# A change to a kernel

A Trainium2 kernel in raw Bass. Each change is traced through the code before it is run; then its result is given, and at the end why.

## The inputs

From the reference program:

~~~python
D_MODEL = 1024
BATCH = 1
SEQ = 512
DEPTH = 1
MLA_HEADS = 8
MLA_NOPE = 64
MLA_ROPE = 32
MLA_QK = MLA_NOPE + MLA_ROPE
MLA_V = 64
Q_LORA = 256
KV_LORA = 128
ROPE_THETA = 10000.0
Q_BLOCK = 128
RWKV_HEADS = 8
RWKV_HEAD = 64
RWKV_WIDTH = RWKV_HEADS * RWKV_HEAD
DECAY_LORA = 64
AAA_LORA = 64
GATE_LORA = 128
RWKV_SLAB = 3 * RWKV_WIDTH + DECAY_LORA + AAA_LORA + GATE_LORA
GN_EPS = 64e-5
IN_SIZES = (Q_LORA, KV_LORA, MLA_ROPE, RWKV_SLAB, D_MODEL, D_MODEL)
D_IN = sum(IN_SIZES)
N_EXPERTS = 32
TOP_K = 4
D_FF = D_MODEL
SWIGLU_LIMIT = 7.0
SWIGLU_ALPHA = 1.702
EXPERT_BLOCK = 128
NORM_EPS = 1e-6
kernel_name = 'hybrid_mla_rwkv7_moe_adaln'
~~~

The reference program's inputs, by name, type and shape:

~~~text
x: float32 [1, 512, 1024]
c: float32 [1, 1024]
positions: int32 [1, 512]
ada_w: float32 [1, 1024, 6144]
ada_b: float32 [1, 6144]
norm_mix_w: float32 [1, 1024]
norm_ffn_w: float32 [1, 1024]
w_in: float32 [1, 1024, 4256]
q_a_norm_w: float32 [1, 256]
w_q_up: float32 [1, 256, 768]
kv_a_norm_w: float32 [1, 128]
w_kv_up: float32 [1, 128, 1024]
q_norm_w: float32 [1, 96]
k_norm_w: float32 [1, 96]
w_o_mla: float32 [1, 512, 1024]
rwkv_mu: float32 [1, 1792]
rwkv_w0: float32 [1, 512]
rwkv_w2: float32 [1, 64, 512]
rwkv_a0: float32 [1, 512]
rwkv_a2: float32 [1, 64, 512]
rwkv_g2: float32 [1, 128, 512]
rwkv_k_k: float32 [1, 512]
rwkv_k_a: float32 [1, 512]
rwkv_r_k: float32 [1, 8, 64]
rwkv_ln_w: float32 [1, 512]
rwkv_ln_b: float32 [1, 512]
rwkv_w_o: float32 [1, 512, 1024]
w_out: float32 [1, 1024, 1024]
w_router: float32 [1, 1024, 32]
b_router: float32 [1, 32]
w_gate_up: float32 [1, 32, 1024, 2048]
b_gate_up: float32 [1, 32, 2048]
w_down: float32 [1, 32, 1024, 1024]
b_down: float32 [1, 32, 1024]
~~~

## The kernel

This version passes the check below. Parts that the changes do not touch are left out, as marked.

~~~python
import math
from contextlib import ExitStack
import concourse.bass as bass
from concourse import mybir
F32 = mybir.dt.float32
F32R = mybir.dt.float32r
BF16 = mybir.dt.bfloat16
I32 = mybir.dt.int32
U32 = mybir.dt.uint32
ALU = mybir.AluOpType
ACT = mybir.ActivationFunctionType
AX_X = mybir.AxisListType.X
P = 128
SEQ, D = 512, 1024
SBUF_END = 229344
NT, KD = SEQ // P, D // P
HEADS, NOPE, ROPE, DV = 8, 64, 32, 64
QK = NOPE + ROPE
HALF = ROPE // 2
Q_LORA, KV_LORA = 256, 128
WIDTH = 512
FT = WIDTH // P
# ... lines 23 to 28 left out
N_EXP, TOP_K, D_FF = 32, 4, 1024
# ... lines 30 to 33 left out
TURN_PARTS = (6.28125, 0.0019340515136718750, 6.283185307179586 - 6.28125 - 0.0019340515136718750)
JOBS = 64
# ... lines 36 to 42 stand in the diff
                  ("a0", 4), ("k_k", 4), ("k_a", 4), ("r_k", 4), ("ln_w", 4), ("ln_b", 4)):
    ROWS[_name] = (_n, _k)
    _n += _k
N_ROWS = _n
class Steps:
    def __init__(self, sem, names):
        self.sem, self.value, self.count = sem, {n: i + 1 for i, n in enumerate(names)}, 0
# ... lines 50 to 54 left out
    def at(self, name):
        return self.sem, self.value[name]
def names(fmt, n):
    return [fmt.format(i) for i in range(n)]
class Space:
    def __init__(self, nc, ctx, a):
        self.nc, self.ctx, self.a = nc, ctx, a
    def sb(self, ctx, **shapes):
        return [ctx.enter_context(self.nc.sbuf_tensor(f"sb_{name}", shape, dt)) for name, (shape, dt) in shapes.items()]
    def sem(self, ctx, name):
        return ctx.enter_context(self.nc.semaphore(name))
    def steps(self, ctx, name, order):
        return Steps(self.sem(ctx, name), order)
    def col(self, name, i=0):
        return self.cols[:, ROWS[name][0] + i:ROWS[name][0] + i + 1]
# ... lines 70 to 80 left out
LO, RKV, MLA, OA, OB, GA, GB, WOUT, N_CHUNKS = 0, 1, 4, 5, 6, 7, 9, 11, 13
# ... lines 82 to 88 left out
    chunk, at = (OA, OB)[j // KD], slice(P * (j % KD), P * (j % KD) + P)
    return slot(g, chunk)[:, :, at], g.o_hi[:, j % O_AHEAD, :, :], low_slot(g, chunk)[:, :, at]
def branch_hi(g, sc, j):
    raw, hi, _ = branch_piece(g, j)
    return sc.copy(hi, raw)
def branch_lo(g, ve, j):
    raw, hi, lo = branch_piece(g, j)
# ... lines 96 to 110 left out
        mm = te.matmul(out[STRIP * c:STRIP * c + STRIP, :], g.cond[:, k, :], w[:, 512 * c:512 * c + 512], start=(k == 0), stop=(k == KD - 1))
    return mm
STRIP = 32
# ... lines 114 to 125 left out
        vec = g.steps(ctx, "a_vec", ["rows", "zero", "cols", "cond", "rstd", "mod", "w_hi", "mcol", "gain"]
                      + [x for k in ks for x in [f"hx{k}"] + ([f"w_lo{k // 2}"] if k % 2 else [])])
        act = g.steps(ctx, "a_act", ["sig", "sq0", "sq1", "sq2", "sq3", "std"] + names("xn{}", NT) + names("h{}", KD))
        pe = g.steps(ctx, "a_pe", ["rows"] + names("k{}", 6) + names("t{}", HALF_K) + ["k6", "k7", "mcol"] + names("t{}", KD)[HALF_K:])
        ps = g.ps
# ... lines 131 to 287 left out
    for base in (0, -64):
        select(g.eye64[:, :], [[-1, 64]], ALU.not_equal, 1.0, base, 1)
    def copy_chunks(dst, src):
        for at in (slice(0, 64), slice(64, P)):
            step(pool.tensor_copy(dst[at, :], src[at, at]))
    whole = g.causal[:, :]
# ... lines 294 to 362 left out
        vec = g.steps(ctx, "b_vec", names("hl{}", KD) + ["not_mu", "w0", "w1", "w2", "l0", "l1"] + [x for i in f4 for x in (f"r{i}", f"w{i + 3}")] + ["late0"]
                      + [x for i in f4 for x in [f"k{i}", f"kk0{i}"] + ([f"w{i + 7}"])] + ["late1", "gain2"] + decay_names(0) + decay_names(1)
                      + ["nm", "rn", "w11", "v0"] + names("kk{}", 4) + forms(0) + ["wm"] + forms(1) + ["v1"] + decay_names(2) + forms(2) + ["v2", "v3"]
                      + decay_names(3) + forms(3) + names("bv{}", 4))
        block = ctx.enter_context(nc.Block())
        bank = {n: g.ps[j % BANKS] for j, n in enumerate(outs)}
# ... lines 369 to 644 left out
def phase_rwkv(nc, g):
    with ExitStack() as ctx:
        fts, pair = range(FT), range(2)
        UNITS = 2 * NT
# ... lines 649 to 652 left out
        (g.tok, g.square) = g.sb(ctx, tok=([P, 2, NT, 4, P], F32), square=([P, 2, SEQ], F32))
# ... lines 654 to 665 left out
        order = [f"gm{f}{r}" for r in pair for f in fts] + [f"tm{f}{t}" for t in range(NT) for f in fts] + names("tr{}", FT)
# ... lines 667 to 708 left out
        vec = g.steps(ctx, "c_vec", vec_names)
        block = ctx.enter_context(nc.Block())
        ps = g.ps
# ... lines 712 to 1062 left out
        prob = g.qk[:, 0, :, :].rearrange("p h n -> p (h n)").rearrange("p (a n) -> p a n", n=SEQ)
        cols_in = g.sem(ctx, "norm_cols_in")
        groups = [(t, h, n) for t, n in enumerate((4, 2, 1, 1)) for h in range(0, HEADS, n)]
        ts, units = range(NT), range(len(groups))
# ... lines 1067 to 1078 left out
        vec = g.steps(ctx, "d_vec", ["ones"] + names("yn{}", FT)
                      + [x for t in ts for x in [f"{n}{t}" for n in ("red", "c1_", "s2_", "c2_", "s1_", "o1_", "o2_", "rk", "k0_", "k1_", "kr_")]
                         + ([f"tq{t - 1}0", f"tq{t - 1}1", f"fr{t - 1}", f"fs{t - 1}"] if 0 < t < NT - 1 else []) + [f"rq{t}"]]
                      + ["mx0", "ng0", "mx1", "ng1", "tq30", "tq31", "fr2", "fs2", "fr3", "fs3"]
                      + [x for u in units for x in ([f"ov{u - 3}"] if u >= 3 else []) + ([f"mx{u}", f"ng{u}"] if u >= 2 else []) + ([f"rs{u - 1}"] if u else [])
                         + ([f"wl{AHEAD_AT.index(u - 1)}"] if u - 1 in AHEAD_AT else [])] + [f"rs{len(units) - 1}", f"ov{len(units) - 3}", f"ov{len(units) - 2}", f"ov{len(units) - 1}"])
# ... lines 1085 to 1095 left out
        ps = g.ps
        last = len(units) - 1
# ... lines 1098 to 1354 left out
        ks, ts = range(KD), range(NT)
# ... lines 1356 to 1358 left out
        through = [f"g{x}{2 * i + 1}" for x in "ab" for i in range(4)] + [f"w3{n}" for n in range(4)]
        pe = g.steps(ctx, "e_pe", tiles)
        js, fs = range(2 * KD), range(FT)
# ... lines 1362 to 1366 left out
        both = [x for i in ks[:-1] for x in ((f"gb{i}", f"m{i}") + ((f"p{6 + i // 2}",) if i % 2 else ()))] + ["s0", "gb7", "m7"]
        evens = [x for n in range(4) for t in ts for x in ([f"w{t}{n}", f"x_w{t}{n}"] + (["p11"] if (t, n) == (0, 2) else []))]
        vec = g.steps(ctx, "e_vec", names("ol{}", FT) + [f"wl{O_AHEAD}"] + names("yl{}", FT) + [x for j in js[O_AHEAD + 1:KD + O_AHEAD] for x in [f"wl{j}"] + ([f"p{j // 4 - 1}"] if j in (6, 10) else [])]
                      + [x for i in ks for x in [f"ob{i}"] + ([f"wl{KD + O_AHEAD + i}"] if O_AHEAD + i < KD else [])]
                      + [x for i in range(4) for x in (f"ga{2 * i}", f"ga{2 * i + 1}", f"p{i + 2}")] + both + names("s{}", 8)[1:] + ["p9", "p10"] + evens)
        block = ctx.enter_context(nc.Block())
        bank = {n: g.ps[(j + 4) % 8] for j, n in enumerate(tiles)}
# ... lines 1374 to 1593 left out
class Turns:
    def __init__(self, sem, order):
        self.sem, self.place, self.n, self.done, self.led = sem, {s: i + 1 for i, s in enumerate(order)}, len(order), 0, 0
# ... lines 1597 to 1601 left out
    def first(self, name):
# ... lines 1603 to 1606 left out
    def again(self):
        self.done = 0
    def at(self, name, turn):
        return self.sem, self.n * turn + (self.n + self.place[name])
    def before(self, name, turn):
        return self.sem, self.n * turn + self.place[name]
G, CAP = 3, 96
SLOTS, UP, DOWN = 12, 8, 4
SPARE = SLOTS - UP
BLOCKS = SEQ // CAP + 1
def load_up(g, sp, s, e, k):
    src = g.a["w_gate_up"][0][e, P * k:P * k + P, :]
    sp.dma_start(g.w_raw[:, s, :], src.rearrange("a p n -> p (a n)")).then_inc(g.raw_in[s], 16)
def load_down(g, sp, s, e, q, sem):
    src = g.a["w_down"][0][e, 2 * P * q:2 * P * q + 2 * P, :]
# ... lines 1622 to 1625 left out
    po.indirect_dma_start(out=g.x_slot[0:CAP, :], out_offset=None, in_=g.h2_rows[:, :], in_offset=bass.IndirectOffsetOnAxis(ap=at, axis=0),
                          bounds_check=SEQ - 1, oob_is_err=False).then_inc(g.x_in, 16)
def add_rows(g, po, at, sem):
    po.indirect_dma_start(out=g.out[0], out_offset=bass.IndirectOffsetOnAxis(ap=at, axis=0), in_=g.y[0:CAP, :], in_offset=None,
                          bounds_check=SEQ - 1, oob_is_err=False, compute_op=ALU.add).then_inc(sem, 16)
def phase_route(nc, g):
    with ExitStack() as ctx:
        area = g.w_raw[:, UP:SLOTS, :].rearrange("p a n -> p (a n)")
        h2 = area[:, 0:NT * D].rearrange("p (t d) -> p t d", t=NT)
        xT = area[:, NT * D:2 * NT * D].rearrange("p (k n) -> p k n", k=KD)
        (g.route_rows, g.top_i, g.slot_i, g.job_i, g.in_slot, g.in_job, g.in_prob, g.prob_hi, g.prob_lo, g.mask, g.ones_b, g.later_b,
# ... lines 1637 to 1642 stand in the diff
        wide_bias = g.bias[0:N_EXP, :, :].rearrange("p s n -> p (s n)")
        narrow_bias = g.bias[N_EXP:2 * N_EXP, 0, :]
        mask, block_sum, mask_one = g.mask, g.block_sum, rows[:, 256:384].rearrange("p (t e) -> p t e", t=NT)
        choice = rows[:, 512:1024].rearrange("p (t k e) -> p t k e", t=NT, k=TOP_K)
        chosen = rows[:, 1024:1536].rearrange("p (t k e) -> p t k e", t=NT, k=TOP_K)
        placed = rows[:, 1536:2048].rearrange("p (t k e) -> p t k e", t=NT, k=TOP_K)
        whole, part = (rows[:, 2048 + 128 * i:2176 + 128 * i].rearrange("p (t e) -> p t e", t=NT) for i in range(2))
        weight = g.weight
# ... lines 1651 to 1657 stand in the diff
        neg, total, inv = rows[:, 2776:2780], rows[:, 2780:2784], rows[:, 2784:2788]
        ex = rows[:, 2788:2804].rearrange("p (t k) -> p t k", t=NT)
        place, slot_f, job_f = (rows[:, 2804 + 16 * i:2820 + 16 * i] for i in range(3))
# ... lines 1661 to 1674 stand in the diff
        ps = g.ps
        @block.sync
        def _(sp):
            sp.dma_start(wide_bias, g.a["b_gate_up"][0][:, 0:512 * G]).then_inc(bias_in, 16)
            sp.dma_start(narrow_bias, g.a["b_gate_up"][0][:, 512 * G:]).then_inc(bias_in, 16)
            for t in ts:
                sp.dma_start(g.b_down[N_EXP * t:N_EXP * t + N_EXP, :], g.a["b_down"][0]).then_inc(down_in, 16)
# ... lines 1682 to 1685 left out
            sp.dma_start(g.bias_rows[:, 0:512 * G], wide_bias).then_inc(g.bias_out, 16)
            sp.dma_start(g.bias_rows[:, 512 * G:], narrow_bias).then_inc(g.bias_out, 16)
            sp.wait_ge(down_in, 16 * NT)
            sp.wait_ge(g.h2_out, 16 * NT)
            sp.wait_ge(*pe.at("lgT"))
            for k in ks[:4]:
# ... lines 1692 to 1697 stand in the diff
            po.wait_ge(*pool.at("x_slot"))
            po.wait_ge(g.h2_out, 16 * NT)
            po.wait_ge(*vec.at("tok"))
            gather_rows(g, po, g.row_of[0:CAP, 0:1])
            po.tensor_tensor(chosen, choice, wide(g.prob[:, :, :]), ALU.mult).then_inc(*pool("chosen"))
            po.wait_ge(*pool.at("chosen"))
            po.tensor_tensor(weight[:, :, :], chosen[:, :, 0, :], chosen[:, :, 1, :], ALU.add).then_inc(*pool("w1"))
# ... lines 1705 to 1708 left out
        def _(sc):
# ... lines 1710 to 1720 left out
            for part in (wide_bias, narrow_bias):
                up = part.rearrange("p (n a) -> p n a", a=2)[:, :, 1]
# ... lines 1723 to 1730 left out
        def _(te):
# ... lines 1732 to 1755 left out
            te.matmul(ps[2][:, 0:N_EXP], g.ones[0:1, :], c_row, start=True, stop=True).then_inc(*pe("cb"))
# ... lines 1757 to 1759 left out
            te.wait_ge(*vec.at("lgT"))
            te.wait_ge(*vec.at("merge"))
# ... lines 1762 to 1781 stand in the diff
            te.matmul(ps[7][:, 0:N_EXP], block_sum[0:N_EXP, :], g.later_b[0:N_EXP, 0:N_EXP], start=True, stop=True).then_inc(*pe("base"))
            te.wait_ge(*pool.at("no_slot"))
            for u in range(NT * TOP_K):
# ... lines 1785 to 1798 left out
        def _(ve):
            def then(ins, name):
                ins.then_inc(*vec(name))
                ve.wait_ge(*vec.at(name))
# ... lines 1803 to 1812 left out
            ve.tensor_copy(logitsT, ps[0][:, :]).then_inc(*vec("lgT"))
# ... lines 1814 to 1817 left out
            then(ve.tensor_tensor(logits, ps[2][:, 0:N_EXP].unsqueeze(1).broadcast_to([P, NT, N_EXP]), logits, ALU.add), "lg")
# ... lines 1819 to 1824 left out
            ve.tensor_copy(idx, g.top_i[:, :, 0:TOP_K]).then_inc(*vec("idx"))
            ve.tensor_scalar(neg, top[:, :, 0], -1.0, None, ALU.mult).then_inc(*vec("neg"))
            experts = g.iota_row[:, 0:N_EXP].unsqueeze(1).unsqueeze(1).broadcast_to([P, NT, TOP_K, N_EXP])
            ve.wait_ge(*vec.at("neg"))
            then(ve.tensor_tensor(choice, experts, wide(idx), ALU.is_equal), "choice")
# ... lines 1830 to 1838 stand in the diff
                then(ve.scalar_tensor_tensor(block_sum[:, :], counts, float(CAP * (i + 1)), block_sum[:, :], ALU.is_gt, ALU.add), f"b{i}")
            ve.wait_ge(*pe.at("rank"))
            in_expert = ps[1][:, 0:N_EXP * NT].rearrange("p (t e) -> p t e", t=NT)
            then(ve.tensor_scalar(part, in_expert, 1.0 / CAP, 0.5 / CAP - 0.5, ALU.mult, ALU.add), "part")
# ... lines 1843 to 1849 stand in the diff
            then(ve.tensor_tensor(rank, rank, part, ALU.add), "rank")
            then(ve.tensor_tensor(placed, choice, rank.unsqueeze(2).broadcast_to([P, NT, TOP_K, N_EXP]), ALU.mult), "placed")
            then(ve.tensor_reduce(place.rearrange("p (t k) -> p t k", t=NT), placed, AX_X, ALU.add), "place")
            then(ve.tensor_copy(g.place_i[:, :], place), "place_i")
            ve.tensor_scalar(g.slot_i[:, :], g.place_i[:, :], P - 1, None, ALU.bitwise_and).then_inc(*vec("slot_i"))
            then(ve.tensor_scalar(g.job_i[:, :], g.place_i[:, :], 7, None, ALU.logical_shift_right), "job_i")
            ve.tensor_copy(slot_f, g.slot_i[:, :]).then_inc(*vec("slot_f"))
            then(ve.tensor_copy(job_f, g.job_i[:, :]), "job_f")
            units = NT * TOP_K
            goal = g.goal[:, :, :].rearrange("p t k -> p (t k)")
# ... lines 1860 to 1868 left out
            then(ve.tensor_tensor(g.prob[:, :, :], ex, inv.unsqueeze(2).broadcast_to([P, NT, TOP_K]), ALU.mult), "prob")
            share = g.prob[:, :, :].rearrange("p t k -> p (t k)")
            then(ve.tensor_copy(g.prob_hi[:, :], share), "prob_hi")
            ve.tensor_tensor(g.prob_lo[:, :], share, g.prob_hi[:, :].bitcast(F32), ALU.subtract).then_inc(*vec("prob_lo"))
# ... lines 1873 to 1876 left out
            then(ve.tensor_scalar(job_end, ps[5][:, 0:64], g.iota_part[:, 0:1], float(N_EXP), ALU.subtract, ALU.add), "js")
            jobs = g.iota_row[:, 0:JOBS]
            ve.tensor_tensor(oh_lt, jobs, job_end, ALU.is_ge).then_inc(*vec("jg"))
            ve.wait_ge(*pe.at("tok"))
            then(ve.tensor_scalar(g.row_of[:, :], ps[0][:, 0:JOBS], float(EMPTY), None, ALU.add), "goal")
            ve.tensor_scalar(g.row_of[:, :], g.row_of[:, :], 2, None, ALU.logical_shift_right).then_inc(*vec("tok"))
            ve.wait_ge(*vec.at("prob_lo"))
            shares(1, g.prob_lo).then_inc(*vec("in_lo"))
# ... lines 1885 to 1891 stand in the diff
            ve.tensor_scalar(g.table[0:1, 0:1], ps[5][0:1, 64:65], -1.0, None, ALU.add).then_inc(*vec("nb"))
            then(ve.tensor_copy(g.prob_of[:, :], ps[2][:, 0:JOBS]), "prob0")
            ve.tensor_tensor(g.prob_of[:, :], g.prob_of[:, :], ps[2][:, JOBS:2 * JOBS], ALU.add).then_inc(*vec("prob_of"))
GATED_MAX = ALPHA * LIMIT / (1.0 + math.exp(-ALPHA * LIMIT))
def phase_experts(nc, g):
    with ExitStack() as ctx:
        (g.xT, g.bias_part, g.aT, g.row, g.tick, g.last_quarter, g.biased) = g.sb(ctx, xT=([P, KD, CAP], F32), bias_part=([P, 2, 512], F32), aT=([P, KD, CAP], F32), row=([P, 1], I32), tick=([P, 3], F32),
             last_quarter=([P, 512], F32), biased=([P, G, 512], F32))
        ts = range(NT)
        act_out, gated_c, up_c = (g.mod[:, i, 0:256 * G].rearrange("p (b n) -> p b n", b=G) for i in range(3))
        ps = g.ps
        up_bank, down_bank, turn_bank = ps[0:3], ps[3:6], ps[6:8]
        pe = Turns(g.sem(ctx, "m_pe"), ["tr0", "tr1", "xt0", "xt1"])
        act = Turns(g.sem(ctx, "m_act"), ["aT", "quarter", "xh", "gc0", "gc1", "gc2", "y"])
        vec = Turns(g.sem(ctx, "m_vec"), ["aT", "ad0", "ad1", "ad2", "uc0", "ac0", "uc1", "ac1", "uc2", "ac2", "row", "xl", "share", "goal", "yw", "y"])
# ... lines 1907 to 1909 left out
        last_in = [g.sem(ctx, f"last_in{q}") for q in range(DOWN)]
        last_stored = g.sem(ctx, "last_stored")
        ticked = g.sem(ctx, "ticked")
        x_in, y_out = g.x_in, g.sem(ctx, "y_out")
        first_pe = g.steps(ctx, "first_pe", ["xt0", "xt1", "wT", "bd0", "bd1", "xt2", "bd2"])
# ... lines 1915 to 1921 stand in the diff
        last_act = g.steps(ctx, "last_act", ["aT", "y"])
        last_vec = g.steps(ctx, "last_vec", ["aT", "share", "goal", "yw", "y"])
        out_set = g.sem(ctx, "out_set")
        gate = g.mod[:, 3, :]
# ... lines 1926 to 1928 left out
        def expert(eng, job):
            return eng.value_load(g.table[0:1, bass.ds(job + 1, 1)], min_val=0, max_val=N_EXP - 1)
# ... lines 1931 to 1936 left out
        def loaded(s, turn):
            return raw_in[s], 16 * turn + (16 if s >= UP else 32)
        def loaded_later(s, turn):
# ... lines 1940 to 1947 left out
        def _(sp):
            def rest_of_turn(turn, e, after):
# ... lines 1950 to 1952 left out
                for q in range(DOWN):
                    sp.wait_ge(*was_used(down_slot(q), turn))
# ... lines 1955 to 1961 stand in the diff
                sp.wait_ge(*first_vec.at(f"xb{NT + i}"))
                sp.dma_start(g.out[0, P * t:P * t + P, :], g.x[:, t, :]).then_inc(out_set, 16)
            def loads(turn, e, after, first=0):
                for k in range(first, SPARE):
                    sp.wait_ge(*was_used(up_slot(k), turn))
                    load_up(g, sp, up_slot(k), after, k)
                rest_of_turn(turn, e, after)
# ... lines 1969 to 1975 stand in the diff
            e = expert(sp, last)
            sp.wait_ge(g.row_in, 16 * last + 32)
            for q in range(DOWN):
                sp.wait_ge(*was_used(UP + q, last))
# ... lines 1980 to 1982 left out
        def _(te):
# ... lines 1984 to 1988 left out
            def up(s, k, raw=g.w_raw):
                first, last = k == 0, k == UP - 1
# ... lines 1991 to 1996 left out
            def down(s, q):
                for r in range(2):
                    first, last, k = q == 0 and r == 0, q == DOWN - 1 and r == 1, 2 * q + r
                    for j in range(G):
                        for c in range(G):
                            at = slice(STRIP * c, STRIP * c + STRIP)
# ... lines 2003 to 2008 stand in the diff
                te.wait_ge(*act.before("xh", turn))
                for b in range(G):
# ... lines 2011 to 2024 left out
            last = last_job(te)
# ... lines 2026 to 2044 left out
            te.wait_ge(x_in, 32)
# ... lines 2046 to 2052 stand in the diff
                for k in range(UP):
                    if k == AHEAD:
                        activations_turned(turn, pe)
                    if k < from_kept:
                        te.wait_ge(kept_in[k], 16)
                        up(k, k, kept).then_inc(used[up_slot(k)], 1)
                    else:
                        te.wait_ge(*loaded(up_slot(k), turn))
                        up(up_slot(k), k).then_inc(used[up_slot(k)], 1)
                te.wait_ge(x_in, 16 * turn + 48)
                te.wait_ge(*act.at("aT", turn))
                te.wait_ge(*vec.at("aT", turn))
                for i in range(2):
                    features(i).then_inc(*pe(f"xt{i}"))
                te.wait_ge(*act.before("y", turn))
                te.wait_ge(*vec.before("y", turn))
                te.wait_ge(*first_vec.at("gb7"))
# ... lines 2070 to 2080 stand in the diff
            te.wait_ge(*act.before("y", last))
            te.wait_ge(*vec.before("y", last))
            for q in range(DOWN):
# ... lines 2084 to 2087 left out
        def _(sc):
# ... lines 2089 to 2098 left out
            def gated(b):
                gate = g.biased[:, b, :].rearrange("p (n a) -> p n a", a=2)[:, :, 0]
# ... lines 2101 to 2105 left out
            last = last_job(sc)
# ... lines 2107 to 2113 left out
            quarter().then_inc(*act.first("quarter"))
            load_bias(g, sc, slice(1, 2))
            sc.wait_ge(*first_pe.at("xt2"))
            features_copy().then_inc(*act.first("xh"))
# ... lines 2118 to 2124 stand in the diff
                sc.wait_ge(*vec.before("ad2", turn))
                quarter().then_inc(*act("quarter"))
                load_bias(g, sc, bass.ds(expert(sc, turn + 2), 1))
# ... lines 2128 to 2130 left out
                for b in range(G):
                    sc.wait_ge(*vec.at(f"ad{b}", turn))
                    gated(b).then_inc(*act(f"gc{b}"))
# ... lines 2134 to 2139 stand in the diff
            sc.wait_ge(*last_pe.at("d"))
            rows().then_inc(*last_act("y"))
        @block.gpsimd
        def _(po):
            def tick(i):
                po.tensor_tensor(g.tick[:, i:i + 1], g.ones[:, 0:1], g.ones[:, 0:1], ALU.mult).then_inc(ticked, 1)
            def spread():
                po.partition_broadcast(g.bias[:, :, :].rearrange("p b n -> p (b n)"), g.bias_row[0:1, 0:512 * G])
                return po.partition_broadcast(g.last_quarter[:, :], g.bias_row[0:1, 512 * G:])
            last = last_job(po)
            po.wait_ge(g.row_in, 16)
            spread().then_inc(*pool.credit())
            po.wait_ge(*first_vec.at("y"))
            add_rows(g, po, g.row_of[0:CAP, JOBS - 1:JOBS], y_out)
            po.wait_ge(*first_pe.at("xt1"))
# ... lines 2155 to 2183 stand in the diff
                tick(1)
                add_rows(g, po, g.row_now[0:CAP, 0:1], y_out)
# ... lines 2186 to 2188 left out
        def _(ve):
# ... lines 2190 to 2208 left out
            def goal(job):
                return ve.tensor_scalar(g.row_now[:, :], g.row_of[:, job], 0, None, ALU.add)
            def shared(at, rows):
                return ve.scalar_tensor_tensor(g.y[0:CAP, at], rows, g.prob_now[0:CAP, 0:1], gate[0:CAP, at], ALU.mult, ALU.mult)
            def wide_rows():
# ... lines 2214 to 2216 left out
            def turned_rows():
# ... lines 2218 to 2224 left out
            last = last_job(ve)
# ... lines 2226 to 2239 left out
            for b in range(G):
                added(b).then_inc(*vec.first(f"ad{b}"))
            for b in range(G):
                ve.wait_ge(*act.before(f"gc{b}", 0))
                clipped(b).then_inc(*vec.first(f"uc{b}"))
                ve.wait_ge(*vec.before(f"uc{b}", 0))
                activated(b).then_inc(*vec.first(f"ac{b}"))
# ... lines 2247 to 2253 stand in the diff
                ve.wait_ge(*done(UP_DONE, turn))
                for b in range(G):
# ... lines 2256 to 2265 left out
                share(bass.ds(turn, 1)).then_inc(*vec("share"))
                goal(bass.ds(turn, 1)).then_inc(*vec("goal"))
                ve.wait_ge(*vec.at("share", turn))
                ve.wait_ge(*done(DOWN_DONE, turn))
                wide_rows().then_inc(*vec("yw"))
# ... lines 2271 to 2276 stand in the diff
            share(bass.ds(last, 1)).then_inc(*last_vec("share"))
            goal(bass.ds(last, 1)).then_inc(*last_vec("goal"))
            ve.wait_ge(*last_vec.at("share"))
            ve.wait_ge(*last_pe.at("d"))
            wide_rows().then_inc(*last_vec("yw"))
# ... lines 2282 to 2284 left out
def decoder_layer(nc, a, out):
    with ExitStack() as ctx:
# ... lines 2287 to 2289 left out
        (g.x, g.mod, g.cols, g.eps, g.ones, g.ident, g.head_ones, g.later, g.iota_row, g.iota_part, g.goal, g.b_router,
         g.w_router, g.w_gain, g.mod_cols, g.squares) = g.sb(ctx, x=([P, NT, D], F32), mod=([P, 4, D], F32), cols=([P, N_ROWS], F32), eps=([P, 2], F32),
             ones=([P, P], F32), ident=([P, P], F32), head_ones=([P, P], F32), later=([P, P], F32),
             iota_row=([P, P], F32), iota_part=([P, 1], F32), goal=([P, NT, TOP_K], F32), b_router=([P, N_EXP], F32),
# ... lines 2294 to 2301 left out
        with ExitStack() as mixer:
            ring_at = SBUF_END - nc.sbuf_bytes_remaining
            (g.ring, g.yT, g.Bt, g.gate, g.AR) = g.sb(mixer, ring=([P, RING, 4096], F32), yT=([P, FT, SEQ], F32), Bt=([P, FT, SEQ], F32),
                                                      gate=([P, FT, SEQ], F32), AR=([P, FT, NT, 2, P], F32))
# ... lines 2306 to 2326 left out
            (g.mla_in, g.tab, g.kr, g.small, g.ss2) = g.sb(mixer, mla_in=([P, NT, MLA_IN], F32),
                 tab=([P, 4, NT, HALF], F32), kr=([P, NT, ROPE], F32), small=([P, 6, NT], F32), ss2=([P, 2, NT], F32))
            g.up_in = g.sem(mixer, "up_weights_in")
            g.lo_out = g.sem(mixer, "h_lo_out")
            first = g.ring[:, OB % RING, :]
# ... lines 2332 to 2354 left out
        with ExitStack() as moe:
            assert SBUF_END - nc.sbuf_bytes_remaining == ring_at
            (g.w_space, g.bias, g.b_down, g.job_of, g.table, g.prob_of, g.row_of, g.place_i, g.prob, g.wT, g.weight, g.unused, g.x_slot, g.y, g.row_now,
             g.prob_now, g.bias_row) = g.sb(
                moe, w_space=([P, SLOTS, 2048], F32), bias=([P, G, 512], F32), b_down=([P, D], F32), job_of=([P, JOBS], F32),
                table=([1, JOBS + 1], I32), prob_of=([P, JOBS], F32), row_of=([P, JOBS], I32), place_i=([P, NT * TOP_K], I32), prob=([P, NT, TOP_K], F32),
# ... lines 2361 to 2387 left out
~~~

## The check

Each version is built for the chip and then run in the instruction-level simulator with its race detector on. The run must end, and the outputs must be finite and agree with the reference within bounds. A version can fail by a data race, a semaphore race, a deadlock, NaN or inf, wrong values, a read of memory that it has not written, or a refusal by the build. The simulator fills memory that was never written with NaN and refuses most reads of bytes that still belong to an earlier tile.

## Change 1, to the kernel above

~~~diff
--- before.py
+++ after.py
@@ -36,7 +36,9 @@
 EMPTY = 2 * SEQ * TOP_K
 RING = 3
 O_AHEAD = 3
-LEAST_JOBS, MOST_JOBS = N_EXP, N_EXP + (SEQ * TOP_K) // (96 + 1)
+LEAST_JOBS, MOST_JOBS = N_EXP, N_EXP + (SEQ * TOP_K) // 80
+PAIRS = 14
+LARGE, FIXED = N_EXP - PAIRS, 3
 ROWS = {}
 _n = 0
 for _name, _k in (("c", 8), ("norm_mix_w", 8), ("q_a_norm_w", 2), ("kv_a_norm_w", 1), ("mu", NMU), ("w0", 4),
@@ -1637,6 +1639,8 @@
          g.fourfold, g.block_sum) = g.sb(ctx, route_rows=([P, NT * D + 256], F32), top_i=([P, NT, 8], U32), slot_i=([P, NT * TOP_K], I32), job_i=([P, NT * TOP_K], I32),
              in_slot=([P, NT * TOP_K, P], F32R), in_job=([P, NT * TOP_K, JOBS], F32R), in_prob=([P, NT * TOP_K, 2, JOBS], F32R), prob_hi=([P, NT * TOP_K], F32R), prob_lo=([P, NT * TOP_K], F32R),
              mask=([P, NT, 4, N_EXP], BF16), ones_b=([P, P], BF16), later_b=([P, P], BF16), fourfold=([N_EXP, P], BF16), block_sum=([P, P], BF16))
+        (key_bias, key_row, order_col, less_b, place_b, short_b, beats, ranked) = g.sb(ctx, key_bias=([P, N_EXP], F32), key_row=([P, N_EXP], F32), order_col=([P, 8], F32), less_b=([P, N_EXP], BF16),
+             place_b=([P, P], BF16), short_b=([P, P], BF16), beats=([P, N_EXP], BF16), ranked=([P, 4, N_EXP], BF16))
         rows = g.route_rows[:, :]
         job_end, oh_lt = (rows[:, 64 * i:64 * i + 64] for i in range(2))
         merge = rows[:, 128:160]
@@ -1651,7 +1655,7 @@
         logits = rows[:, 2432:2560].rearrange("p (t e) -> p t e", t=NT)
         rank = rows[:, 2560:2688].rearrange("p (t e) -> p t e", t=NT)
         base = rows[:, 2688:2720]
-        home, over = rows[:, 2900:2932], rows[:, 2932:2964]
+        over = rows[:, 2932:2964]
         ss, rstd = rows[:, 2720:2724], rows[:, 2724:2728]
         top = rows[:, 2728:2760].rearrange("p (t k) -> p t k", t=NT)
         idx = rows[:, 2760:2776].rearrange("p (t k) -> p t k", t=NT)
@@ -1661,14 +1665,14 @@
         c_row, logitsT = rows[0:1, 2868:2900], rows[:, 3072:3584]
         in_job = rows[:, 3072:4096].rearrange("p (u j) -> p u j", j=JOBS)
         ts, ks = range(NT), range(KD)
-        pe = g.steps(ctx, "f_pe", names("h{}", KD) + ["c", "cb", "lgT", "lg", "count", "rank", "js", "base", "tok", "prob_of", "table", "total"])
+        pe = g.steps(ctx, "f_pe", names("h{}", KD) + ["c", "cb", "lgT", "lg", "ahead", "order", "count", "rank", "js", "base", "tok", "prob_of", "table", "total"])
         act = g.steps(ctx, "f_act", ["std"] + [f"h{k}" for k in ks[1::2]] + ["ones_b", "later_b"] + names("xr{}", NT) + ["bias_up"] + names("ex{}", NT))
         vec = g.steps(ctx, "f_vec", ["ss"] + [f"h{k}" for k in ks[0::2]] + ["rstd", "merge", "c", "lgT", "lg0", "lg"]
                       + names("max{}", NT) + names("mi{}", NT) + ["idx", "neg", "choice", "mask", "mask2", "later4",
-                         "home", "over", "b0", "b1", "b2", "b3", "b4", "part", "whole", "spread", "home_at", "base", "extra", "rank", "placed", "place", "place_i", "slot_i", "job_i", "slot_f", "job_f"]
+                         "over", "beats", "ranked", "place_col", "b0", "b1", "b2", "b3", "b4", "part", "whole", "spread", "home_at", "over_at", "base", "extra", "rank", "placed", "place", "place_i", "slot_i", "job_i", "slot_f", "job_f"]
                       + [f"{x}{h}" for h in range(2) for x in ("in_slot", "in_job", "in_tok")]
-                      + ["inv", "prob", "prob_hi", "prob_lo", "in_hi", "js", "jg", "goal", "tok", "in_lo", "je", "lt", "more", "table", "tab", "nb", "prob0", "prob_of"])
-        pool = g.steps(ctx, "f_pool", ["no_slot", "x_slot", "chosen", "w1", "w2", "weight"])
+                      + ["inv", "prob", "prob_hi", "prob_lo", "in_hi", "js", "jg", "goal", "tok", "in_lo", "je", "lt", "more", "home", "table", "tab", "nb", "prob0", "prob_of"])
+        pool = g.steps(ctx, "f_pool", names("o{}", 14) + ["orders", "no_slot", "x_slot", "chosen", "w1", "w2", "weight"])
         bias_in, down_in = g.sem(ctx, "bias_in"), g.sem(ctx, "down_in")
         wide = lambda x: x.unsqueeze(3).broadcast_to([P, NT, TOP_K, N_EXP])
         block = ctx.enter_context(nc.Block())
@@ -1692,6 +1696,29 @@
                 load_up(g, sp, UP + k, slice(1, 2), k)
         @block.gpsimd
         def _(po):
+            rank_col = g.iota_part[0:N_EXP, 0:1]
+            col = lambda i: order_col[0:N_EXP, i:i + 1]
+            made = iter(range(14))
+            def then(ins):
+                name = f"o{next(made)}"
+                ins.then_inc(*pool(name))
+                po.wait_ge(*pool.at(name))
+            then(po.memset(less_b[:, :], -1.0))
+            then(po.tensor_scalar(key_row[0:N_EXP, :], g.iota_row[0:N_EXP, 0:N_EXP], -4.0 * SEQ, FIXED * 4.0 * SEQ, ALU.mult, ALU.add))
+            then(po.tensor_scalar(key_row[0:N_EXP, :], key_row[0:N_EXP, :], 0.0, 0.5, ALU.max, ALU.add))
+            then(po.tensor_tensor(key_bias[0:N_EXP, :], g.later[0:N_EXP, 0:N_EXP], key_row[0:N_EXP, :], ALU.subtract))
+            then(po.tensor_scalar(col(0), rank_col, -4.0 * SEQ, FIXED * 4.0 * SEQ, ALU.mult, ALU.add))
+            then(po.tensor_scalar(col(1), col(0), 0.0, 0.0, ALU.max, ALU.add))
+            then(po.tensor_tensor(key_bias[0:N_EXP, :], key_bias[0:N_EXP, :], col(1).broadcast_to([N_EXP, N_EXP]), ALU.add))
+            then(po.tensor_scalar(col(2), rank_col, -1.0, float(PAIRS), ALU.add, ALU.min))
+            then(po.tensor_tensor(col(2), col(2), rank_col, ALU.add))
+            then(po.tensor_scalar(col(2), col(2), 0.0, float(P), ALU.max, ALU.mult))
+            then(po.tensor_scalar(col(4), rank_col, LARGE - 0.5, 0.0, ALU.is_gt, ALU.add))
+            then(po.tensor_scalar(col(5), rank_col, float(P), -P * (2.0 * LARGE + PAIRS - 2), ALU.mult, ALU.add))
+            then(po.tensor_tensor(col(5), col(4), col(5), ALU.mult))
+            then(po.tensor_tensor(col(2), col(2), col(5), ALU.add))
+            po.tensor_copy(place_b[0:N_EXP, :], col(2).broadcast_to([N_EXP, P]))
+            po.tensor_scalar(short_b[0:N_EXP, :], col(4).broadcast_to([N_EXP, P]), float(STRIP), 0.0, ALU.mult, ALU.add).then_inc(*pool("orders"))
             po.memset(g.in_slot[:, :, CAP:P].bitcast(F32), 0.0).then_inc(*pool("no_slot"))
             po.wait_ge(*pool.at("no_slot"))
             po.memset(g.x_slot[:, :], 0.0).then_inc(*pool("x_slot"))
@@ -1762,20 +1789,30 @@
             for t in ts:
                 mm = te.matmul(ps[3][:, N_EXP * t:N_EXP * t + N_EXP], logitsT[:, P * t:P * t + P], merge, start=True, stop=True)
             mm.then_inc(*pe("lg"))
-            def rank(t):
-                for s in range(t + 1):
-                    mm = te.matmul(ps[1][:, N_EXP * t:N_EXP * t + N_EXP], g.later_b[:, :] if s == t else g.ones_b[:, :], mask[:, s, 0, :],
-                                   start=(s == 0), stop=(s == t))
-                return mm
+            def rank():
+                te.matmul(ps[1][:, 0:P], g.later_b[:, :], mask[:, :, 0, :], start=True, stop=False)
+                for t in ts[:-1]:
+                    n = NT - 1 - t
+                    te.matmul(ps[1][:, N_EXP * (t + 1):P], g.ones_b[:, :], mask[:, t, 0, :].unsqueeze(1).broadcast_to([P, n, N_EXP]), start=False, stop=False)
             keep_busy(18)
             te.wait_ge(*vec.at("mask2"))
             te.wait_ge(*act.at("later_b"))
             for t in ts:
-                mm = te.matmul(ps[4][:, 0:P], mask[:, t, :, :].rearrange("p a e -> p (a e)"), g.ones_b[:, :], start=(t == 0), stop=(t == NT - 1))
-            mm.then_inc(*pe("count"))
+                mm = te.matmul(ps[4][:, 0:P], mask[:, t, :, :].rearrange("p a e -> p (a e)"), g.ones_b[:, :], start=(t == 0), stop=False)
+            te.wait_ge(*pool.at("orders"))
             for t in ts:
-                mm = rank(t)
-            mm.then_inc(*pe("rank"))
+                te.matmul(ps[6][0:N_EXP, 64:64 + N_EXP], mask[:, t, 0, :], g.ones_b[:, 0:N_EXP], start=(t == 0), stop=False)
+                te.matmul(ps[6][0:N_EXP, 64:64 + N_EXP], less_b[:, :], mask[:, t, 0, :], start=False, stop=False)
+            te.matmul(ps[6][0:N_EXP, 64:64 + N_EXP], g.ident[0:N_EXP, 0:N_EXP], key_bias[0:N_EXP, :], start=False, stop=True).then_inc(*pe("ahead"))
+            rank()
+            te.wait_ge(*vec.at("beats"))
+            te.matmul(ps[6][0:N_EXP, 128:128 + N_EXP], g.ones_b[0:N_EXP, 0:N_EXP], beats[0:N_EXP, :], start=True, stop=True).then_inc(*pe("order"))
+            te.wait_ge(*vec.at("ranked"))
+            by_expert = ranked[0:N_EXP, :, :].rearrange("p a e -> p (a e)")
+            te.matmul(ps[4][:, 0:P], by_expert, short_b[0:N_EXP, :], start=False, stop=True)
+            te.matmul(ps[7][0:N_EXP, 64:65], ranked[0:N_EXP, 0, :], place_b[0:N_EXP, 0:1], start=True, stop=True).then_inc(*pe("count"))
+            te.matmul(ps[1][:, 0:P], short_b[0:N_EXP, :], by_expert, start=False, stop=True)
+            te.matmul(ps[7][:, 128:128 + N_EXP], place_b[0:N_EXP, :], ranked[0:N_EXP, 0, :], start=True, stop=True).then_inc(*pe("rank"))
             keep_busy(5)
             te.wait_ge(*vec.at("b4"))
             te.matmul(ps[5][:, 0:64], g.fourfold[:, :], block_sum[0:N_EXP, 0:64], start=True, stop=True).then_inc(*pe("js"))
@@ -1830,9 +1867,13 @@
             then(ve.tensor_reduce(mask_one, choice.rearrange("p t k e -> p t e k"), AX_X, ALU.add), "mask")
             ve.tensor_copy(mask[:, :, :, :], mask_one.unsqueeze(2).broadcast_to([P, NT, 4, N_EXP])).then_inc(*vec("mask2"))
             ve.tensor_copy(g.fourfold[:, :].rearrange("p (a e) -> p a e", a=4), g.later[0:N_EXP, 0:N_EXP].unsqueeze(1).broadcast_to([N_EXP, 4, N_EXP])).then_inc(*vec("later4"))
-            ve.tensor_scalar(home, g.iota_row[:, 0:N_EXP], float(P), None, ALU.mult).then_inc(*vec("home"))
-            ve.tensor_scalar(over, g.iota_row[:, 0:N_EXP], -2.0 * P, float(P * (N_EXP - 1)), ALU.mult, ALU.add).then_inc(*vec("over"))
+            ve.tensor_scalar(over, g.iota_row[:, 0:N_EXP], -1.0 * P, float(P * (N_EXP - 1)), ALU.mult, ALU.add).then_inc(*vec("over"))
+            ve.wait_ge(*pe.at("ahead"))
+            ve.tensor_scalar(beats[0:N_EXP, :], ps[6][0:N_EXP, 64:64 + N_EXP], 0.0, None, ALU.is_gt).then_inc(*vec("beats"))
+            ve.wait_ge(*pe.at("order"))
+            ve.tensor_scalar(ranked[0:N_EXP, :, :], ps[6][0:N_EXP, 128:128 + N_EXP].unsqueeze(1).broadcast_to([N_EXP, 4, N_EXP]), g.iota_part[0:N_EXP, 0:1], None, ALU.is_equal).then_inc(*vec("ranked"))
             ve.wait_ge(*pe.at("count"))
+            ve.tensor_scalar(order_col[0:N_EXP, 6:7], ps[7][0:N_EXP, 64:65], 1.0 / P, None, ALU.mult).then_inc(*vec("place_col"))
             counts = ps[4][:, 0:P]
             then(ve.tensor_scalar(block_sum[:, :], counts, float(CAP), 1.0, ALU.is_gt, ALU.add), "b0")
             for i in range(1, BLOCKS - 1):
@@ -1843,7 +1884,9 @@
             then(ve.tensor_scalar(whole, part, ROUND, ROUND, ALU.add, ALU.subtract), "whole")
             each = lambda row: row.unsqueeze(1).broadcast_to([P, NT, N_EXP])
             then(ve.scalar_tensor_tensor(part, whole, float(P - CAP), in_expert, ALU.mult, ALU.add), "spread")
+            home = ps[7][:, 128:128 + N_EXP]
             ve.tensor_tensor(part, part, each(home), ALU.add).then_inc(*vec("home_at"))
+            then(ve.tensor_tensor(over, over, home, ALU.subtract), "over_at")
             ve.wait_ge(*pe.at("base"))
             then(ve.scalar_tensor_tensor(base, ps[7][:, 0:N_EXP], float(P), over, ALU.mult, ALU.add), "base")
             then(ve.scalar_tensor_tensor(rank, whole, 0.5, each(base), ALU.is_gt, ALU.mult), "extra")
@@ -1885,7 +1928,8 @@
             then(ve.scalar_tensor_tensor(job_end, job_end, -1.0, block_sum[:, 0:64], ALU.add, ALU.add), "je")
             then(ve.tensor_tensor(job_end, jobs, job_end, ALU.is_lt), "lt")
             then(ve.tensor_tensor(g.job_of[:, :], oh_lt, job_end, ALU.mult), "more")
-            ve.tensor_tensor(g.job_of[:, :], g.job_of[:, :], g.ident[:, 0:JOBS], ALU.add).then_inc(*vec("table"))
+            then(ve.tensor_scalar(oh_lt[0:N_EXP, :], jobs[0:N_EXP, :], order_col[0:N_EXP, 6:7], None, ALU.is_equal), "home")
+            ve.tensor_tensor(g.job_of[0:N_EXP, :], g.job_of[0:N_EXP, :], oh_lt[0:N_EXP, :], ALU.add).then_inc(*vec("table"))
             ve.wait_ge(*pe.at("table"))
             ve.tensor_copy(g.table[0:1, 1:1 + JOBS], ps[6][0:1, 0:JOBS]).then_inc(*vec("tab"))
             ve.wait_ge(*pe.at("total"))
@@ -1915,7 +1959,7 @@
         first_act = g.steps(ctx, "first_act", ["xh", "wT"])
         first_vec = g.steps(ctx, "first_vec", ["y", "xl"] + [x for i in range(2 * NT) for x in (f"gb{i}", f"xb{i}")])
         AHEAD = 2
-        KEPT_TURN, KEPT = 19, 3
+        KEPT_TURN, KEPT = FIXED - 1, 3
         kept = ctx.enter_context(nc.sbuf_tensor("sb_kept", [P, KEPT, 2048], F32))
         kept_in = [g.sem(ctx, f"kept_in{k}") for k in range(KEPT)]
         last_pe = g.steps(ctx, "last_pe", ["tr0", "tr1", "d"])
@@ -1955,7 +1999,7 @@
                     load_down(g, sp, down_slot(q), e, q, raw_in[down_slot(q)])
             last = last_job(sp)
             for k in range(KEPT):
-                src = g.a["w_gate_up"][0][KEPT_TURN + 1:KEPT_TURN + 2, P * k:P * k + P, :]
+                src = g.a["w_gate_up"][0][FIXED - 1:FIXED, P * k:P * k + P, :]
                 sp.dma_start(kept[:, k, :], src.rearrange("a p n -> p (a n)")).then_inc(kept_in[k], 16)
             rest_of_turn(0, slice(0, 1), slice(1, 2))
             for i, (t, n) in enumerate(bias_units[NT:]):
@@ -1969,7 +2013,7 @@
             with sp.Fori(1, KEPT_TURN) as turn:
                 e, after = expert(sp, turn), expert(sp, turn + 1)
                 loads(turn, bass.ds(e, 1), bass.ds(after, 1))
-            loads(KEPT_TURN, slice(KEPT_TURN, KEPT_TURN + 1), slice(KEPT_TURN + 1, KEPT_TURN + 2), KEPT)
+            loads(KEPT_TURN, bass.ds(expert(sp, KEPT_TURN), 1), slice(FIXED - 1, FIXED), KEPT)
             with sp.Fori(KEPT_TURN + 1, last) as turn:
                 e, after = expert(sp, turn), expert(sp, turn + 1)
                 loads(turn, bass.ds(e, 1), bass.ds(after, 1))
@@ -2003,6 +2047,23 @@
                             te.matmul(down_bank[j][at, 0:256], g.aT[:, k, at], g.w_raw[:, s, 1024 * r + 256 * j:1024 * r + 256 * j + 256], start=first, stop=last)
                         mm = te.matmul(down_bank[j][CAP:P, 0:256], g.aT[:, k, STRIP * j:STRIP * j + STRIP], g.w_raw[:, s, 1024 * r + 256 * G:1024 * r + 1024],
                                        start=first, stop=last)
+                return mm
+            places = ((0, 1), (2, 0), (1, 2), (0, 1))
+            def up_short(s, k, raw=g.w_raw):
+                first, last = k == 0, k == UP - 1
+                a, b = slice(STRIP, 2 * STRIP), slice(2 * STRIP, CAP)
+                for group in (((0, 0, a, 0), (0, 1, b, 0), (1, 2, a, 1), (0, 3, a, 3)), ((1, 0, b, 1), (2, 1, a, 2), (2, 2, b, 2), (1, 3, b, 3))):
+                    for bank, c, tokens, n in group:
+                        mm = te.matmul(up_bank[bank][STRIP * c:STRIP * c + STRIP, :], g.xT[:, k, tokens], raw[:, s, 512 * n:512 * n + 512], start=first, stop=last)
+                return mm
+            def down_short(s, q):
+                for r in range(2):
+                    first, last, k = q == 0 and r == 0, q == DOWN - 1 and r == 1, 2 * q + r
+                    a, b = (g.aT[:, k, STRIP * c:STRIP * c + STRIP] for c in places[k // 2])
+                    for j in range(2):
+                        for c, tokens, n in ((0, a, j + 2), (1, a, j), (2, b, j), (3, b, j + 2)):
+                            at = 1024 * r + 256 * n
+                            mm = te.matmul(down_bank[j][STRIP * c:STRIP * c + STRIP, 0:256], tokens, g.w_raw[:, s, at:at + 256], start=first, stop=last)
                 return mm
             def activations_turned(turn, marks):
                 te.wait_ge(*vec.before("ac1", turn))
@@ -2046,7 +2107,7 @@
             features(0).then_inc(*first_pe("xt2"))
             features(1).then_inc(*pe.credit())
             bias_down(2)
-            def job(turn, loaded, from_kept=0):
+            def job(turn, loaded, up, down, from_kept=0):
                 pe.again()
                 te.wait_ge(*vec.before("ad2", turn))
                 te.wait_ge(*act.before("xh", turn))
@@ -2070,11 +2131,14 @@
                 for q in range(DOWN):
                     te.wait_ge(*loaded(down_slot(q), turn))
                     down(down_slot(q), q).then_inc(used[down_slot(q)], 1)
-            with te.Fori(0, KEPT_TURN) as turn:
-                job(turn, loaded)
-            job(KEPT_TURN, loaded, KEPT)
-            with te.Fori(KEPT_TURN + 1, last) as turn:
-                job(turn, loaded_later)
+            job(0, loaded, up, down)
+            job(1, loaded, up_short, down)
+            job(KEPT_TURN, loaded, up, down_short, KEPT)
+            with te.Fori(KEPT_TURN + 1, 2 * PAIRS + 1, 2) as turn:
+                job(turn, loaded_later, up_short, down)
+                job(turn + 1, loaded_later, up, down_short)
+            with te.Fori(2 * PAIRS + 1, last) as turn:
+                job(turn, loaded_later, up, down)
             activations_turned(last, last_pe)
             te.wait_ge(*last_act.at("aT"))
             te.wait_ge(*last_vec.at("aT"))
@@ -2118,7 +2182,13 @@
             for b in range(G):
                 sc.wait_ge(*vec.before(f"ad{b}", 0))
                 gated(b).then_inc(*act.first(f"gc{b}" if b < G - 1 else "y"))
-            with sc.Fori(0, last) as turn:
+            def short_rows():
+                for c, tokens in ((0, 1), (3, 2)):
+                    for j in range(2):
+                        mm = sc.copy(g.y[STRIP * tokens:STRIP * tokens + STRIP, 256 * (j + 2):256 * (j + 2) + 256], down_bank[j][STRIP * c:STRIP * c + STRIP, 0:256])
+                return mm
+            def turn_of(turn, rows):
+                act.again()
                 sc.wait_ge(*pe.at("tr0", turn))
                 turned_copy().then_inc(*act("aT"))
                 sc.wait_ge(*pool.at("spread", turn))
@@ -2134,6 +2204,12 @@
                 sc.wait_ge(*vec.at("share", turn))
                 sc.wait_ge(*done(DOWN_DONE, turn))
                 rows().then_inc(*act("y"))
+            turn_of(0, rows)
+            with sc.Fori(1, 2 * PAIRS + 1, 2) as turn:
+                turn_of(turn, rows)
+                turn_of(turn + 1, short_rows)
+            with sc.Fori(2 * PAIRS + 1, last) as turn:
+                turn_of(turn, rows)
             sc.wait_ge(*last_pe.at("tr0"))
             turned_copy().then_inc(*last_act("aT"))
             sc.wait_ge(*last_vec.at("share"))
@@ -2155,29 +2231,32 @@
             gather_rows(g, po, g.row_of[0:CAP, 1:2])
             po.wait_ge(*pe.credit())
             gather_rows(g, po, g.row_of[0:CAP, 2:3])
-            def turn_of_rows(turn):
+            STATIC = LEAST_JOBS - 2
+            for turn in range(STATIC):
+                pool.again()
                 po.wait_ge(g.row_in, 16 * turn + 32)
                 po.wait_ge(*vec.before("ad2", turn))
                 po.wait_ge(*act.before("quarter", turn))
                 spread().then_inc(*pool("spread"))
+                if turn == STATIC - 1:
+                    po.wait_ge(ticked, 1)
+                    tick(2)
                 po.wait_ge(*vec.at("row", turn))
                 gather_rows(g, po, g.row[0:CAP, 0:1])
                 po.wait_ge(*vec.at("y", turn))
+                if turn == 0:
+                    po.wait_ge(out_set, 16 * NT)
                 add_rows(g, po, g.row_now[0:CAP, 0:1], y_out)
-            po.wait_ge(out_set, 16 * NT)
-            for turn in range(LEAST_JOBS - 2):
-                pool.again()
-                turn_of_rows(turn)
-            with po.Fori(LEAST_JOBS - 2, last) as turn:
+            with po.Fori(STATIC, last) as turn:
                 pool.again()
                 po.wait_ge(g.row_in, 16 * turn + 32)
                 po.wait_ge(*vec.before("ad2", turn))
                 po.wait_ge(*act.before("quarter", turn))
-                po.wait_ge(ticked, 3 * turn + 1 - 3 * (LEAST_JOBS - 2))
+                po.wait_ge(ticked, 3 * turn + 2 - 3 * STATIC)
                 tick(2)
                 spread().then_inc(*pool("spread"))
                 po.wait_ge(*vec.at("row", turn))
-                po.wait_ge(ticked, 3 * turn + 2 - 3 * (LEAST_JOBS - 2))
+                po.wait_ge(ticked, 3 * turn + 3 - 3 * STATIC)
                 tick(0)
                 gather_rows(g, po, g.row[0:CAP, 0:1])
                 po.wait_ge(*vec.at("y", turn))
@@ -2247,7 +2326,15 @@
             ve.wait_ge(*pe.credit())
             features_copy().then_inc(*vec.first("y"))
             biases(2)
-            with ve.Fori(0, last) as turn:
+            def short_wide_rows():
+                for j in range(2):
+                    mm = shared(slice(256 * j, 256 * j + 256), down_bank[j][0:CAP, 0:256])
+                return mm
+            def short_turned_rows():
+                at = slice(512, D)
+                return shared(at, g.y[0:CAP, at])
+            def turn_of(turn, wide_rows, turned_rows):
+                vec.again()
                 ve.wait_ge(*pe.at("tr1", turn))
                 turned_copy().then_inc(*vec("aT"))
                 ve.wait_ge(*act.at("quarter", turn))
@@ -2271,6 +2358,12 @@
                 ve.wait_ge(*vec.at("yw", turn))
                 ve.wait_ge(*act.at("y", turn))
                 turned_rows().then_inc(*vec("y"))
+            turn_of(0, wide_rows, turned_rows)
+            with ve.Fori(1, 2 * PAIRS + 1, 2) as turn:
+                turn_of(turn, wide_rows, turned_rows)
+                turn_of(turn + 1, short_wide_rows, short_turned_rows)
+            with ve.Fori(2 * PAIRS + 1, last) as turn:
+                turn_of(turn, wide_rows, turned_rows)
             ve.wait_ge(*last_pe.at("tr1"))
             turned_copy().then_inc(*last_vec("aT"))
             ve.wait_ge(y_out, 16 * last + 16)
~~~

### Trace

1. Hunks in order.
- Constants: `MOST_JOBS` = 32 + 2048//80 = 57, `PAIRS` 14, `LARGE` 18, `FIXED` 3.
- New route tensors `key_bias` to `ranked`; `home` leaves `rows`.
- Step lists: pe gains "ahead", "order"; vec "beats", "ranked", "place_col", "over_at"; pool o0..o13, "orders".
- GpSimd preamble builds `key_bias`, `order_col`, `place_b`, `short_b`.
- TensorE: `rank()` reshaped, new groups in ps[6], ps[7], tail matmuls on ps[4], ps[1].
- VectorE reads ps[6], ps[7]; `home` is ps[7][:,128:160]; table one-hot from `order_col` column 6.
- `KEPT_TURN` = 2, kept weights from expert 2; sync loads adjusted.
- `up_short`, `down_short`; paired loops on te, sc, ve.
- GpSimd expert loop: `tick(2)` added, `ticked` waits shifted, `out_set` wait moved.

2. Step names. `then(` is called 14 times on GpSimd, matching `names("o{}", 14)`. The pe code order is ahead, order, count, rank. The vec code order is over, beats, ranked, place_col, b0, later home_at, over_at, base, and more, home, table. Both equal the lists.

3. GpSimd preamble. Every operand is in SBUF, and each `then` waits on its producer. `place_b` is copied without an increment, and the `short_b` instruction behind it carries "orders". The Trainium skill, GPSIMD Engine Reference, says each core takes its share of instruction N+1 after finishing N; both cover partitions 0 to 31. Whether the detector counts the later increment for the copy is not printed. `col(3)` is never read. Column 6 is written by VectorE alone.

4. Places. `col(2)` for rank r is 128·max(0, min(r−1,14)+r), plus (128r − 128·48) for r ≥ 18. This gives r=0→0, 1→1, 2→3, 15→29, 16→30, 17→31, 18→32−30=2, 19→4, 31→28. That is a permutation of 0..31 with short experts at 2, 4, …, 28. The values 128·n with n ≤ 31 are exact in bf16.

5. Ranking. ps[6][i,64+j] = count_i − count_j + bias, and the bias adds 2048·max(0,3−i) − 2048·max(0,3−j) − 0.5 + later. Experts 0, 1, 2 get ranks 0, 1, 2, so places 0, 1, 3. On the diagonal the value is −0.5 for a strict `later`; its build is left out. The last matmul is fp32 onto a bf16 group, each matmul having matching operands.

6. PSUM accumulation bits. ps[4] opens with `start=(t == 0)` and closes after starts in ps[6] and ps[1]. ps[1] opens in `rank()` and closes after starts in ps[6] and ps[7]. No foreign start lands in either bank in the printed lines; the target of `keep_busy` is left out and it is not called between them. In ps[6] and ps[7] each group is finished before the next start.

7. Bank ps[6]. VectorE reads "beats" after `pe.at("ahead")`; the "order" matmul waits `vec.at("beats")`; "ranked" waits `pe.at("order")`. These alternate cleanly.

8. Bank ps[7]. TensorE runs `te.matmul(ps[7][0:N_EXP, 64:65], ...).then_inc(*pe("count"))`, then the ps[1] matmul, then `te.matmul(ps[7][:, 128:128 + N_EXP], place_b..., ...).then_inc(*pe("rank"))`, with no wait among the three. VectorE runs `ve.wait_ge(*pe.at("count"))` and then reads `ps[7][0:N_EXP, 64:65]` for "place_col". Is that read ordered against the "rank" write?
- TensorE last waited on `vec.at("ranked")`, which precedes "place_col", so the write does not follow the read.
- VectorE waited only for "count"; `ve.wait_ge(*pe.at("rank"))` comes after b4, so the read does not follow the write.
- The read covers partitions 0 to 31 and the write covers 0 to 127, so both touch quadrant 0 of the same bank, at columns 64 and 128 to 159.
The Trainium skill, PSUM — Partial Sum Buffer, states that a different address in one bank and quadrant still collides, and that guards go by bank and quadrant. Nothing orders this pair, on any input.

9. Remaining ps[7] uses. "base" is written after `vec.at("b4")`, while VectorE reads `home` at "home_at" and "over_at" before `ve.wait_ge(*pe.at("base"))`. TensorE's write to ps[7][:,0:32] follows b4 plus the "js" matmul, VectorE's reads follow b4 plus three operations, and neither side waits for the other in the printed lines; one line between "js" and "base" is not printed. This looks like a second unordered pair in that bank, on all four quadrants.

10. VectorE neighbours. `over` is written at "over" and read at "over_at" after many waited `then` steps. `part` from "home_at" is covered by the wait in "over_at". `oh_lt` is rewritten at "home" after the waited "more".

11. Which job is kept? Job 2 is a short expert chosen at run time, yet kept weights come from expert 2. Sync's `loads(2, expert(2), slice(2,3), KEPT)` loads up weights for the job after, job 3, which is expert 2 by step 5. TensorE's `job(2, …, up, down_short, KEPT)` likewise runs up for job 3 and down for job 2, and `job(1, …, up_short, down)` runs up for job 2. The pairing is consistent. `sp.Fori(1, 2)` makes one trip.

12. Loops. te covers turns 0, 1, 2, then 3..28 in pairs, then 29..last−1; sc and ve cover 0, then 1..28, then 29..last−1. Even turns 2..28 are short on all three engines. `last` is at least 31.

13. Capacity. Adding 32 to a short expert's count makes counts above 64 overflow, and its slots start at 32, matching token slices 32:64 and 64:96. In `up_short` and `down_short` each bank and quadrant holds one group. `short_rows` takes bank j quadrant 0 (tokens a, n=j+2) and quadrant 3 (tokens b, n=j+2), as written by `down_short`. The layouts behind `places` depend on left-out lines.

14. Short rows. ScalarE reads `down_bank[j]` quadrants 0 and 3 while `short_wide_rows` on VectorE reads `down_bank[j][0:CAP]`, quadrants 0 to 2. Both wait only for "share" and `DOWN_DONE`. Quadrant 0 of banks 3 and 4 is therefore read by two engines unordered, and reads against reads collide by the same rule. This arrives later, at turn 2.

15. `ticked`. With STATIC = 30, turn 29 waits for 1 and `tick(2)` gives 2. The source of the first increment is left out; the old wait for 1 at turn 30 implies one. Turn 30 waits 2, ticks to 3, waits 3, ends at 5; turn 31 waits 5. The counts agree. `out_set` still precedes the loop's first `add_rows`.

16. Weighing. Names, shapes, places and semaphore counts hold, and the build meets no printed obstacle. The first fault is the ps[7] pair of step 8, unordered on every schedule in the route phase, followed by step 9 and the two-engine read of step 14. The remaining doubt is whether the detector treats disjoint columns of one bank as a conflict. The run is expected to stop on a PSUM bank conflict.

Verdict before the run: it fails with a data race (chance of passing: 22 in 100).

### Result

The version failed with a data race.

~~~text
PsumBankConflict: PSUM bank conflict (core 0): DVE READ(bank7) and the earlier PE WRITE(bank7) both use PSUM bank 7, partitions 0-31, and nothing orders them: the earlier instruction is PE instruction #3998 and engine DVE is only synchronized with PE instructions through #3996.
Prior Instruction I-7055 :  PE Matmult out=[dt.float32@bank7_set+128:[[512, 128], [1, 32]]] in=[dt.bfloat16@sb_ranked_set:[[128, 32], [1, 32]], dt.bfloat16@sb_place_b_set:[[128, 32], [1, 128]]] start_tensor_calc=True stop_tensor_calc=True tile_size=(32, 128) tile_position=(0, 0)  update:S[f_pe]++1
Current Instruction I-7181 : DVE TensorScalarPtr wait:S[f_pe]>=15 out=[dt.float32@sb_order_col_set+6:[[8, 32], [1, 1]]] in=[dt.float32@bank7_set+64:[[512, 32], [1, 1]], 0.0078125] op0=AluOpType.mult reverse0=False op1=AluOpType.bypass reverse1=False apply_transpose=False is_tensor_scalar_addr=False is_scalar_tensor_tensor=False is_tensor_tensor_scan=False negate_second_output=False  update:S[f_vec]++1
~~~

## Trying a fix

Step 8 found this pair. PE #3998, I-7055, is the "rank" matmul writing `bank7_set+128`; DVE I-7181 reads `bank7_set+64` after f_pe>=15, only "count", through #3996. VectorE must wait for "rank". Steps 9 and 14 name unordered siblings, mended too.

~~~diff
--- before.py
+++ after.py
@@ -1873,5 +1873,5 @@
             ve.wait_ge(*pe.at("order"))
             ve.tensor_scalar(ranked[0:N_EXP, :, :], ps[6][0:N_EXP, 128:128 + N_EXP].unsqueeze(1).broadcast_to([N_EXP, 4, N_EXP]), g.iota_part[0:N_EXP, 0:1], None, ALU.is_equal).then_inc(*vec("ranked"))
-            ve.wait_ge(*pe.at("count"))
+            ve.wait_ge(*pe.at("rank"))
             ve.tensor_scalar(order_col[0:N_EXP, 6:7], ps[7][0:N_EXP, 64:65], 1.0 / P, None, ALU.mult).then_inc(*vec("place_col"))
             counts = ps[4][:, 0:P]
@@ -1886,7 +1886,7 @@
             then(ve.scalar_tensor_tensor(part, whole, float(P - CAP), in_expert, ALU.mult, ALU.add), "spread")
             home = ps[7][:, 128:128 + N_EXP]
+            ve.wait_ge(*pe.at("base"))
             ve.tensor_tensor(part, part, each(home), ALU.add).then_inc(*vec("home_at"))
             then(ve.tensor_tensor(over, over, home, ALU.subtract), "over_at")
-            ve.wait_ge(*pe.at("base"))
             then(ve.scalar_tensor_tensor(base, ps[7][:, 0:N_EXP], float(P), over, ALU.mult, ALU.add), "base")
             then(ve.scalar_tensor_tensor(rank, whole, 0.5, each(base), ALU.is_gt, ALU.mult), "extra")
@@ -2329,5 +2329,7 @@
             def short_wide_rows():
                 for j in range(2):
-                    mm = shared(slice(256 * j, 256 * j + 256), down_bank[j][0:CAP, 0:256])
+                    at = slice(256 * j, 256 * j + 256)
+                    for strip in (slice(STRIP, 2 * STRIP), slice(2 * STRIP, CAP)):
+                        mm = ve.scalar_tensor_tensor(g.y[strip, at], down_bank[j][strip, 0:256], g.prob_now[strip, 0:1], gate[strip, at], ALU.mult, ALU.mult)
                 return mm
             def short_turned_rows():
~~~

"rank" needs only "ranked" and "base" needs "b4", both signalled before the moved waits, so no cycle arises and every printed bank 7 read follows the last write. Short turns leave ScalarE quadrants 0 and 3 and VectorE 1 and 2; columns 0 to 511 of rows 0 to 31 of `g.y` stay stale, but short experts place no token there. The left-out bank of `keep_busy` and untested paired turns remain the risks, so passing is only somewhat likelier than not. Chance of passing: 60 in 100.

The patched version passed the check.

The run shows that the patched version passes in the simulator with the race detector on; it says nothing beyond that check. The three hunks cure their pairs, but none was tested alone. "every printed bank 7 read follows the last write" is false: the "place_col" read precedes the "base" write, which waits for "b4". The patch gives up overlap: "b0" to "b4" wait for "rank", and the `home` reads for "js" and "base". A TensorE wait on `vec.at("over_at")` before "base" would also order step 9's pair.

## Why change 1 failed

The deciding rule comes from the Trainium skill, PSUM — Partial Sum Buffer: accesses by two engines are kept apart per bank and quadrant, whatever the addresses. That page also says a chip raises `PSUM_COLLISION` and colliding reads can return wrong data. Before the change, the printed route-phase lines used bank 7 only for "base", read after `ve.wait_ge(*pe.at("base"))`.

The trace in hindsight. Step 8 decided it. One clause of step 9 is false: no line between "js" and "base" is unprinted, since the hunk ends on the "js" matmul at line 1781 and the "base" matmul is line 1782. The result settles step 16's doubt: the detector treats disjoint columns of one bank and quadrant as a conflict. Step 9's second pair, the "base" write against the `home` reads, is therefore unordered in the printed lines, and the failing run stopped before it. Step 14's two-engine read also lies beyond that stop. The patched version orders the one and splits the other by quadrant; since all hunks ran together, no run shows either pair failing alone. Steps 5, 6, 13 and 15 rested on left-out lines: the build of `later`, the target of `keep_busy`, the layouts behind `places`, and the first `ticked` increment.

To carry over. When a change places a new matmul output in free columns of a PSUM bank, list each TensorE write and each VectorE or ScalarE access to that bank and quadrant, and confirm that waits, direct or through other instructions, order every cross-engine pair. A wait on the matmul that produced the value does not cover later matmuls into the same bank.
